# A change to a kernel

A Trainium2 kernel in raw Bass. Each change is traced through the code before it is run; then its result is given, and at the end why.

## The inputs

From the reference program:

~~~python
D_MODEL = 1024
BATCH = 1
SEQ = 256
DEPTH = 1
N_META = 16
BLOCK_Q = 128
EPS = 1e-6
MLA_HEADS = 8
MLA_Q_RANK = 256
MLA_KV_RANK = 256
MLA_NOPE_DIM = 64
MLA_ROPE_DIM = 32
MLA_V_DIM = 64
MLA_QK_DIM = MLA_NOPE_DIM + MLA_ROPE_DIM
ROPE_THETA = 10000.0
DIFF_HEADS = 4
DIFF_HEAD_DIM = 64
DIFF_V_DIM = 2 * DIFF_HEAD_DIM
DIFF_QK_WIDTH = DIFF_HEADS * 2 * DIFF_HEAD_DIM
DIFF_V_WIDTH = DIFF_HEADS * DIFF_V_DIM
NUM_BUCKETS = 32
MAX_DISTANCE = 128
_S1 = MLA_Q_RANK
_S2 = _S1 + MLA_KV_RANK
_S3 = _S2 + MLA_ROPE_DIM
_S4 = _S3 + DIFF_QK_WIDTH
_S5 = _S4 + DIFF_QK_WIDTH
IN_WIDTH = _S5 + DIFF_V_WIDTH
IN_SPLITS = (_S1, _S2, _S3, _S4, _S5)
MIX_WIDTH = MLA_HEADS * MLA_V_DIM + DIFF_V_WIDTH
PEER_HEADS = 8
PEER_N_KEYS = 128
PEER_N_EXPERTS = PEER_N_KEYS * PEER_N_KEYS
PEER_TOPK = 16
PEER_QUERY_DIM = 256
PEER_SUBKEY_DIM = PEER_QUERY_DIM // 2
PEER_CHUNK = 128
N_ATTN_HEADS = 8
HEAD_DIM = 64
ATTN_WIDTH = N_ATTN_HEADS * HEAD_DIM
N_CONV_GROUPS = 8
CONV_GROUP_DIM = 64
def setup_inputs(seed=0):
    out = dict(first_inputs(seed))
    for name, value in second_inputs(seed + 1).items():
        if name != "x":
            out[name + "_2"] = value
    return out
def setup_inputs(seed=0):
    import zlib
    import numpy as np
    out = dict(_drawn_inputs(seed))
    spreads = {}
    factors = {'mla_q_norm': 6.59,
     'mla_kv_norm': 6.169,
     'mla_qk_norm_q': 6.63,
     'mla_qk_norm_k': 6.446,
     'diff_q_norm': 2.882,
     'diff_k_norm': 3.148,
     'diff_subln': 7.587,
     'b_ada_2': 2.935,
     'norm1_g_2': 8.0,
     'norm2_g_2': 8.0,
     'b_merge_2': 22.513,
     'norm3_g_2': 64.0,
     'final_g_2': 7.941,
     'ffn_norm': 3.338,
     'w_attn_out_2': 3.8}
    for name, (base, spread) in spreads.items():
        noise = np.random.default_rng([zlib.crc32(name.encode()), seed]).standard_normal(out[name].shape)
        drawn = base * np.exp(spread * noise) if base else spread * noise
        out[name] = __import__('jax').numpy.asarray(drawn.astype(out[name].dtype))
    for name, factor in factors.items():
        out[name] = (out[name] * factor).astype(out[name].dtype)
    return out
~~~

## The kernel

This version passes the check below. Parts that the changes do not touch are left out, as marked.

~~~python
import math
from contextlib import ExitStack
import numpy as np
import concourse.bass as bass
from concourse import mybir
F32 = mybir.dt.float32
F32R = mybir.dt.float32r
U32 = mybir.dt.uint32
BF16 = mybir.dt.bfloat16
ACT = mybir.ActivationFunctionType
ALU = mybir.AluOpType
AX = mybir.AxisListType.X
P = 128
D = 1024
KD = D // P
SEQ, META = 256, 16
# ... lines 17 to 19 left out
QT = 2
# ... lines 21 to 23 left out
QK = NOPE + ROPE
HALF = ROPE // 2
DH, DD = 4, 64
# ... lines 27 to 38 left out
FF = 2816
FT = FF // P
SH, SD = 8, 64
CW = 512
class Signal:
    def __init__(self, sem):
        self.sem, self.sent = sem, 0
    def mark(self, ins):
        self.sent += 1
        ins.then_inc(self.sem, 1)
    def step(self, eng, ins):
        self.mark(ins)
        eng.wait_ge(self.sem, self.sent)
# ... lines 52 to 67 left out
def program(nc, t, out):
    ctx = ExitStack()
    with ctx:
        def sb(name, cols, dt=F32, rows=P):
# ... lines 72 to 74 left out
        def signal(name):
            return Signal(sem(name))
        RING, SLOT = 6, 2048
        hx = sb("hx", QT * D)[:].rearrange("p (t d) -> p t d", t=QT)
        ident = sb("ident", P)[:]
        ones = sb("ones", P)[:]
        eps = sb("eps", 1)[:]
# ... lines 82 to 85 left out
        stats = sb("stats", 128)[:]
# ... lines 87 to 91 left out
        lam = sb("lam", 4)[:]
# ... lines 93 to 188 left out
        buffer_of, use_of, before = [], [], []
# ... lines 190 to 224 left out
        nrm = area(arena, 2048, QT * D).rearrange("p (t d) -> p t d", t=QT)
# ... lines 226 to 228 left out
        gated_part = area(arena, 4096, 512)
        g_final = area(arena, 6656, D)
# ... lines 231 to 244 left out
        HI_AT = (7680, 9728, 11776, 13824, 17928, 19976)
        w_hi = [rounded(f"w_hi{i}", arena_at, HI_AT[i], SLOT) for i in range(RING)]
        w_lo = [rounded(f"w_lo{i}", ring_at, SLOT * i, SLOT) for i in range(RING)]
# ... lines 248 to 259 left out
        h_lo = rounded("h_lo", arena_at, 4608, 4 * SEQ).rearrange("p (b n) -> p b n", b=4)
        h_hi = rounded("h_hi", arena_at, 5632, 4 * SEQ).rearrange("p (b n) -> p b n", b=4)
# ... lines 262 to 264 left out
        quad = ctx.enter_context(nc.psum_tensor("quad", [P, 2048], F32))
        psum = [quad[:, 512 * i:512 * (i + 1)] for i in range(4)]
        quad_a = ctx.enter_context(nc.psum_tensor("quad_a", [P, 2048], F32))
# ... lines 268 to 293 left out
        consts, bias_ready = signal("consts"), signal("bias_ready")
        sums, roots = signal("sums"), signal("roots")
        dve, act = signal("dve"), signal("act")
        gains_ready, fill_ready = signal("gains_ready"), signal("fill_ready")
        xn_ready, c_row_ready = signal("xn_ready"), signal("c_row_ready")
        m_ready, p_ready = signal("m_ready"), signal("p_ready")
        a_ready, y_ready = signal("a_ready"), signal("y_ready")
        dk_ready, dq_ready = signal("dk_ready"), signal("dq_ready")
        head_ready = signal("head_ready")
        key_rope_in, heads_squared = signal("key_rope_in"), signal("heads_squared")
        scales_ready, pool_heads = signal("scales_ready"), signal("pool_heads")
        POOL_TURNS = (("k", 0), ("q", 1), ("k", 1))
        lam_sums, lam_exps = signal("lam_sums"), signal("lam_exps")
        stored = sem("stored")
        ld_wq = [sem(f"ld_wq{i}") for i in range(4)]
        ld_keys, ld_gffn = sem("ld_keys"), sem("ld_gffn")
        hn_ready, c_ready = signal("hn_ready"), signal("c_ready")
        ld_ada, ld_ada_bias = [sem(f"ld_ada{i}") for i in range(8)], sem("ld_ada_bias")
        gps, ada_used = signal("gps"), signal("ada_used")
# ... lines 313 to 319 stand in the diff
        rows_ld = [sem(f"rows_ld{i}") for i in range(BUFFERS)]
        rows_used = [sem(f"rows_used{i}") for i in range(BUFFERS)]
        n_ready = signal("n_ready")
        u_front, u_back = signal("u_front"), signal("u_back")
        flipped = signal("flipped")
        b_sums, b_roots = signal("b_sums"), signal("b_roots")
        w_ld = [sem(f"w_ld{i}") for i in range(RING)]
        gu_full, silu_ready, h_ready, down_done = (signal(n) for n in ("gu_full", "silu_ready", "h_ready", "down_done"))
        x_full, x_act, x_dve = signal("x_full"), signal("x_act"), signal("x_dve")
        z_full, z_free, e_ready, sp_ready, prob_ready = (signal(n) for n in ("z_full", "z_free", "e_ready", "sp_ready", "prob_ready"))
        masked = signal("masked")
        rows_hi, rows_lo = signal("rows_hi"), signal("rows_lo")
        log_ready, min_ready, conv_ready, merged_ready = (signal(n) for n in ("log_ready", "min_ready", "conv_ready", "merged_ready"))
        ld_final, out_ready = sem("ld_final"), signal("out_ready")
        hn_in_psum = signal("hn_in_psum")
        keys_picked, rows_spread = signal("keys_picked"), signal("rows_spread")
        acts_ready, gated, diag_ready = signal("acts_ready"), signal("gated"), signal("diag_ready")
# ... lines 337 to 355 left out
        d_jobs += [("wo", n, 0) for n in range(2)] + [("o", i) for i in (5, 6, 7)]
        d_jobs += [("hnT", 0, b) for b in range(2)] + [("yT", 1)] + [("wo", n, 1) for n in range(2)]
        a_jobs = [("c", tt) for tt in range(3)] + [("rope", tt) for tt in range(3)] + [("dk", tt) for tt in range(3)]
        a_jobs += [("dq", tt) for tt in range(QT)]
        for tt in range(3):
# ... lines 361 to 366 left out
        for i, (tt, g) in enumerate(STEPS):
            if 1 <= i < 5:
                a_jobs.append(("keysT", i - 1))
            if i + 1 in LATER:
                a_jobs += [(LATER[i + 1][0] + "T", LATER[i + 1][1], n) for n in range(2)]
            if i:
# ... lines 373 to 379 stand in the diff
        a_jobs += [("pq", 0, 2), ("pq", 0, 3), ("ps", 0, 2), ("ps", 0, 3)]
        a_jobs += [("hnT", 1, b) for b in range(2)]
        QUARTERS1 = (2, 0, 1, 3)
        for n in QUARTERS1:
            a_jobs += [("pq", 1, n), ("ps", 1, n)]
        d_at = {job: n for n, job in enumerate(d_jobs)}
        a_at = {job: n for n, job in enumerate(a_jobs)}
# ... lines 387 to 392 left out
        def full_bank(eng, job, at, lane, full):
            eng.wait_ge(full.sem, at[job] + 1)
            return bank_of(job, at, lane)
        norms, col = [], 0
        for names, n, width in ([[("x", tt) for tt in range(3)], 1, D], [[("c", tt) for tt in range(3)], 2, 256],
# ... lines 398 to 400 left out
            for name in names:
                norms.append((name, col, n, width))
# ... lines 403 to 411 left out
        x_at = {job: n for n, job in enumerate(x_jobs)}
# ... lines 413 to 416 left out
        def ffn_slot(f, parity, c):
            return (FIRST[f] + 3 * parity + c) % RING
# ... lines 419 to 460 left out
        def _(sp):
# ... lines 462 to 515 left out
            sp.wait_ge(d_full.sem, d_at["wo", 0, 1] + 1)
            load_query(3)
            def ffn_loads(f):
# ... lines 519 to 538 left out
                def steady(b, parity, c):
                    if c < 2:
                        sp.wait_ge(gu_full.sem, b * 2 + (f * FT - 2))
                    else:
                        sp.wait_ge(down_done.sem, b * 2 + (f * FT - 2))
# ... lines 544 to 549 left out
            def mix_slot_used(n):
                kind, m = MIX[n]
                job = {"in": ("in", m), "conv": ("ya", 2 * m + 1), "attn": ("yb", 2 * m + 1), "out": ("wo", 2 + m // 2)}[kind]
                sp.wait_ge(x_full.sem, x_at[job] + 1)
            ffn_loads(0)
            w_mix = {"in": t["w_mix_in_2"], "conv": t["w_conv_out_2"], "attn": t["w_attn_out_2"], "out": t["w_out_2"]}
            for n, (kind, m) in enumerate(MIX):
                if n < RING:
                    k = 3 * BLOCKS - RING + n
                    done = (k // 3 + 1) * 2
                    sp.wait_ge((gu_full if k % 3 < 2 else down_done).sem, done)
# ... lines 561 to 563 left out
                cols, width = (MIX_COLS[m], 256) if kind == "in" else (256 * m, 256) if kind == "out" else (512 * m, 512)
                slot = (MIX0 + n) % RING
                sp.dma_start(w_slots[slot].rearrange("p (k n) -> p k n", k=2048 // width), w[:, :, cols:cols + width]).then_inc(w_ld[slot], 16)
# ... lines 567 to 575 stand in the diff
            consts.step(pool, gp.memset(gain_rows, 1.0))
            consts.step(pool, gp.memset(ident, 0.0))
            consts.step(pool, gp.affine_select(out=ident, in_=ident, compare_op=ALU.not_equal, fill=1.0, base=0,
                                               pattern=[[-1, P]], channel_multiplier=1))
            consts.step(pool, gp.memset(ones, 1.0))
            consts.step(pool, gp.memset(eps, EPS))
# ... lines 582 to 587 left out
            def load_ada(*loads):
                for n in loads:
                    s, m, k = ADA[n]
                    buffer, i, _ = ada_place(n)
                    if n >= 8:
                        pool.wait_ge(ada_used.sem, n - (7 if n < ADA_HEAD else 3))
                    src = t["w_ada_2"][0, k * P:(k + 1) * P, (3 * s + m) * D:(3 * s + m + 1) * D]
                    gp.dma_start(buffer, src).then_inc(ld_ada[i], 16)
# ... lines 596 to 629 left out
            def final_scale(s):
                if s == 0:
                    pool.wait_ge(a_free.sem, a_at["ada", "columns"] + 1)
                else:
                    pool.wait_ge(ada_free.sem, len(ADA_JOBS) * (s - 1) + 1)
# ... lines 635 to 638 left out
            for n, (kind, at) in enumerate(ORDER):
# ... lines 640 to 647 left out
                elif n == 6:
                    pool.wait_ge(d_full.sem, d_at["wo", 1, 1] + 1)
                elif n == 8:
                    pool.wait_ge(hn_in_psum.sem, 1)
                elif n == 9:
                    pool.wait_ge(a_full.sem, a_at["ada", ADA_JOBS[-1]] + 1)
                elif 11 <= buffer_of[n] < 15:
                    pool.wait_ge(a_full.sem, a_at["pq", 1, 0] + 1)
                elif buffer_of[n] >= 15:
# ... lines 657 to 663 left out
                used(pool, n)
            begin_sums((1, 0), (1, 1), (1, 2), (2, 0))
            load_ada(*range(24, 56))
# ... lines 667 to 675 stand in the diff
            def root(name, rows=P):
                k, cols, width = norm_at[name]
                sc_e.wait_ge(sums.sem, k + 1)
                roots.mark(ac.activation(rstd[0:rows, cols], stats[0:rows, cols], ACT.Sqrt, bias=eps[0:rows], scale=1.0 / width))
            def evac(job, pairs, scale=1.0):
                bank = full_bank(sc_e, job, a_at, lane_a, a_full)
                for dst, src in pairs(bank):
                    last = ac.activation(dst, src, ACT.Copy, scale=scale)
# ... lines 684 to 688 left out
            ac.dma_start(w_slot[0], t["w_in"][0].rearrange("(k p) n -> p k n", p=P)[:, :, C_C:C_C + 512]).then_inc(ld_c, 16)
# ... lines 690 to 693 left out
            c_ready.mark(ac.activation(c_act, gains[:, GAIN["c_2"]:GAIN["c_2"] + KD], ACT.Silu))
# ... lines 695 to 737 left out
            def evac_heads(which, tt):
# ... lines 739 to 741 left out
                for n in range(2):
                    evac((which + "T", tt, n), lambda b: [(rows[0:QK, 4 * n:4 * n + 4, c:c + r], b[0:QK, 0:4 * r].rearrange("p (h n) -> p h n", h=4))],
                         scale=gains[0:QK, GAIN[gain]:GAIN[gain] + 1])
# ... lines 745 to 751 left out
            def evac_diff_heads():
                for tt in range(3):
                    r = ROWS[tt]
                    evac(("dkT", tt), lambda b: [(dkT[:, :, COL0[tt]:COL0[tt] + r], b[:, 0:4 * r].rearrange("p (h n) -> p h n", h=4))],
                         scale=gains[:, GAIN["diff_k_norm"]:GAIN["diff_k_norm"] + 1])
                for tt in range(QT):
                    evac(("dqT", tt), lambda b: [(dqT[:, :, P * tt:P * tt + P], b[:, :].rearrange("p (h n) -> p h n", h=4))],
                         scale=gains[:, GAIN["diff_q_norm"]:GAIN["diff_q_norm"] + 1])
# ... lines 760 to 767 left out
            for i, (tt, g) in enumerate(STEPS):
                nk = META + P * (tt + 1)
                sc_e.wait_ge(m_ready.sem, i + 1)
                for m in range(4):
                    last = ac.activation(probs[i % 4][:, m, 0:nk], probs[i % 4][:, m, 0:nk], ACT.Exp,
                                         bias=small[:, 16 * i + 4 + m:16 * i + 5 + m],
                                         accum_out=small[:, 16 * i + 8 + m:16 * i + 9 + m])
# ... lines 775 to 834 left out
            def round_slot(f):
                def split(i, parity, c):
                    slot = ffn_slot(f, parity, c)
                    sc_e.wait_ge(w_ld[slot], landed(f, i, parity, c))
                    ac.activation(w_hi[slot], w_slots[slot], ACT.Copy).then_inc(hi_ready.sem, 1)
                return split
            def turn_root(s, tt):
                sc_e.wait_ge(b_sums.sem, QT * s + tt + 1)
                col = slice(2 * s + tt, 2 * s + tt + 1)
                b_roots.mark(ac.activation(rstd[:, col], stats[:, col], ACT.Sqrt, bias=eps, scale=1.0 / D))
            def u_high(s, tt):
# ... lines 846 to 854 left out
                for k in range(4, 8):
                    last = ac.activation(uT[:, k, cols], psum[2 * tt + 1][:, (k - 4) * P:(k - 3) * P], ACT.Identity,
                                         scale=mod[:, s, 1, k:k + 1], bias=mod[:, s, 0, k:k + 1])
# ... lines 858 to 861 left out
            for group in range(QT * GROUPS):
# ... lines 863 to 881 left out
                if (turn, odd) == (4, 1):
                    sc_e.wait_ge(a_free.sem, len(a_jobs))
                    hn_in_psum.mark(ac.activation(hn_side[1], hn[1], ACT.Copy))
            def silu_part(f):
                def tile(j, c):
                    sc_e.wait_ge(gu_full.sem, j + (f * FT + 1))
                    if f or not isinstance(j, int) or j >= 2:
                        sc_e.wait_ge(h_ready.sem, j + (f * FT - 1))
                    ac.activation(silu[:, c % 2], psum[c][:, 0:SEQ], ACT.Silu).then_inc(silu_ready.sem, 1)
                each_block(ac, tile, round_slot(f), f)
# ... lines 892 to 898 stand in the diff
                    else:
                        ada_free.mark(ac.activation(gates[s][:, job * 512:(job + 1) * 512], bank[:, :], ACT.Copy, scale=(0.5, 1.0, 0.5)[s]))
            turn_root(0, 1)
            u_high(0, 1)
            silu_part(0)
            def round_mix(n):
                slot = mix_slot(n)
                sc_e.wait_ge(w_ld[slot], 16 * ((MIX0 + n) // RING + 1))
                if n == 15:
                    sc_e.wait_ge(conv_in.sem, 1)
# ... lines 909 to 918 stand in the diff
                if n:
                    sc_e.wait_ge(x_full.sem, n)
                round_mix(n + 2)
                sc_e.wait_ge(x_full.sem, n + 1)
                bank = psum[4 + n % 4]
# ... lines 924 to 927 left out
                if what in ("q", "k"):
                    last = ac.activation((sqT if what == "q" else skT)[:, 2 * m:2 * m + 2], two, ACT.Copy)
                elif what == "v":
                    last = ac.activation(sv_row[:, :, 256 * m:256 * m + 256], two, ACT.Copy)
                elif what in ("cb", "cc", "cx"):
                    last = ac.activation({"cb": cbT, "cc": ccT, "cx": cxT}[what][:, 2 * m:2 * m + 2], two, ACT.Copy)
                else:
                    for j in range(2):
                        k = 2 * ((n - 12) % 4) + j
                        col = GAIN["b_merge_2"] + (0 if what == "ga" else KD) + k
                        last = ac.activation((sgaT if what == "ga" else sgbT)[:, k], two[:, j], ACT.Sigmoid, bias=gains[:, col:col + 1])
# ... lines 939 to 961 left out
            rows_hi.mark(ac.activation(conv_hi, convT, ACT.Copy))
            x_out(IN - 1)
            sc_e.wait_ge(z_free.sem, len(z_jobs))
            rows_hi.mark(ac.activation(o_hi, oT, ACT.Copy))
            for n in range(22, 26):
                round_mix(n)
            for n in range(4):
                sc_e.wait_ge(merged_ready.sem, n + 1)
                chunk = slice(2 * n, 2 * n + 2)
                rows_hi.mark(ac.activation(merged_hi[:, chunk], sgaT[:, chunk], ACT.Copy))
                if n == 0:
                    round_mix(26)
            sc_e.wait_ge(x_full.sem, x_at["ya", 1] + 1)
            round_mix(27)
            ada_out(2, "columns")
            sc_e.wait_ge(x_full.sem, x_at["yb", 3] + 1)
            for c in range(2):
                round_slot(1)(0, 0, c)
# ... lines 980 to 987 stand in the diff
        def _(pe):
            te = nc.tensor
# ... lines 990 to 993 left out
            def flip(bank, at, src, rows, cols):
                return te.transpose(bank[0:cols, at:at + rows], src, ident[0:rows, 0:rows])
# ... lines 996 to 1007 left out
            def meta_quarters(bank, rows, rhs):
                for k, lhsT in enumerate(rows):
# ... lines 1010 to 1135 left out
            def scores(i):
                tt, g = STEPS[i]
                nk = META + P * (tt + 1)
                for m in range(4):
                    bank = d_bank(("s", i, m))
                    if g < 2:
                        h = 4 * g + m
                        ins = te.matmul(bank[:, 0:nk], qT[0:QK, h, P * tt:P * tt + P], kT[0:QK, h, 0:nk], start=True, stop=True)
                    else:
                        h, c = 2 * (g - 2) + m // 2, DD * (m % 2)
                        ins = te.matmul(bank[:, 0:nk], dqT[c:c + DD, h, P * tt:P * tt + P], dkT[c:c + DD, h, 0:nk], start=True, stop=True)
# ... lines 1147 to 1208 left out
            def over_partitions(bank, s, job):
                if job == "columns":
                    for col in range(2 * KD):
                        m, k = divmod(col, KD)
                        last = te.matmul(bank[:, col:col + 1], ada_sum[s][m][:, k * P:(k + 1) * P], ones[:, 0:1], start=True, stop=True)
                    return last
                return te.matmul(bank[:, :], ones, ada_sum[s][2][:, job * 512:(job + 1) * 512], start=True, stop=True)
# ... lines 1216 to 1245 left out
            def sum_group(group):
                tt, first = group // GROUPS, group % GROUPS * GB
                for slot in range(first, first + GB):
# ... lines 1249 to 1253 left out
                    for half in range(2):
                        cols = slice(512 * half, 512 * half + 512)
                        last = te.matmul(sum_side[tt][:, cols], diag[:, i % DIAGS], rows_of(n)[:, cols], start=(slot == pe_slots[0]),
                                         stop=(slot == pe_slots[-1]), skip_group_check=True)
                    last.then_inc(rows_used[buffer_of[n]], 1)
            pe.wait_ge(d_free.sem, len(d_jobs))
            for group in range(QT * GROUPS):
# ... lines 1261 to 1271 left out
                turn, half = divmod(group - QUERY1_AT, 2)
                if 1 <= turn <= 4 and half == 0:
                    key_scores(1, QUARTERS1[turn - 1])
                if 0 <= turn < 4:
                    query_half(QUARTERS1[turn], half)
# ... lines 1277 to 1286 stand in the diff
                        pe.wait_ge(h_ready.sem, j + (f * FT - 3))
                    parity = c // 2
                    for w in range(2):
                        if c % 2 == 0:
                            pe.wait_ge(lo_ready.sem, split_count(f, i * 2 + parity, w))
                        slot = ffn_slot(f, parity, w)
                        weight = [x.rearrange("p (k n) -> p k n", k=KD) for x in (w_hi[slot], w_lo[slot])]
                        for k in range(KD):
                            if isinstance(j, int) and j == 0 and w == 0 and k % 2 == 0:
                                u_chunk(2 * f, k // 2)
                            for n, (a, b) in enumerate(THREE):
                                last = te.matmul(psum[c][:, w * SEQ:(w + 1) * SEQ], weight[a][:, k, (c % 2) * P:(c % 2 + 1) * P], (u_hi, u_lo)[b][:, k],
                                                 start=(k == 0 and n == 0), stop=(k == KD - 1 and n == 2), skip_group_check=True)
                    last.then_inc(gu_full.sem, 1)
                def down(j, c, i, first=False):
                    pe.wait_ge(h_ready.sem, j + (f * FT + 1))
# ... lines 1303 to 1305 left out
                    slot = ffn_slot(f, parity, 2)
                    weight = [x.rearrange("p (j n) -> p j n", j=2) for x in (w_hi[slot], w_lo[slot])]
                    for tt in range(QT):
                        for m, (a, b) in enumerate(THREE):
                            for n in range(2):
                                last = te.matmul(psum[4 + 2 * tt + n][:, :], (h_hi, h_lo)[a][:, c, tt * P:(tt + 1) * P],
# ... lines 1312 to 1317 stand in the diff
                        pe.wait_ge(h_ready.sem, j + (f * FT + 1))
                        if c % 2 == 0:
                            pe.wait_ge(lo_ready.sem, split_count(f, j // 2, 2))
                        slot = ffn_slot(f, c // 2, 2)
                        weight = [x.rearrange("p (j n) -> p j n", j=2) for x in (w_hi[slot], w_lo[slot])]
                        for m, (a, b) in enumerate(THREE):
                            last = te.matmul(psum[4 + 2 * tt + n][:, :], (h_hi, h_lo)[a][:, c, tt * P:(tt + 1) * P],
                                             weight[b][:, c % 2, n * 512:(n + 1) * 512],
                                             start=False, stop=(j == FT - 1 and m == 2), skip_group_check=True)
                    if (tt, n) == (1, 1):
                        last.then_inc(down_done.sem, 4)
                    else:
                        last.then_inc(down_tile.sem, 1)
# ... lines 1331 to 1334 left out
                with te.Fori(1, 5) as i:
# ... lines 1336 to 1338 left out
                            down(i * 4 + (c - 2), c - 2, i)
                        else:
                            down(i * 4 + (c - 2), c + 2, i - 1)
# ... lines 1342 to 1356 stand in the diff
                n = x_at[job]
                if 4 <= n < 24:
                    pe.wait_ge(x_act.sem, n - 3)
                elif n >= 24:
                    pe.wait_ge(x_dve.sem, n - 23)
                return psum[4 + n % 4]
            def z_bank(job):
# ... lines 1364 to 1366 left out
                return psum[n % 4]
            def out_weights(n, chunks):
                pe.wait_ge(mix_lo_ready.sem, n + 1)
                return [x.rearrange("p (k n) -> p k n", k=chunks) for x in (mix_hi_of(n), w_lo[mix_slot(n)])]
            def mix_weights(n):
                pe.wait_ge(mix_lo_ready.sem, n + 1)
                return [x.rearrange("p (k n) -> p k n", k=KD) for x in (mix_hi_of(n), w_lo[mix_slot(n)])]
            def project_values(n, tt):
                w, u = mix_weights(n), (u_hi, u_lo)
                bank = bank_of(("in", n), x_at, psum[4:])
# ... lines 1377 to 1408 left out
            def attend(r):
                pe.wait_ge(masked.sem, r + 1)
                bank = z_bank(("o", r))
                for h in range(4):
                    c, at_ = SD * (h % 2), SEQ * (h // 2)
# ... lines 1414 to 1418 left out
            pe.wait_ge(ada_free.sem, len(ADA_JOBS))
# ... lines 1420 to 1443 left out
            for name, src, first in (("ya", (conv_hi, conv_lo), 20), ("yb", (o_hi, o_lo), 22)):
                pe.wait_ge(rows_lo.sem, 1 if name == "ya" else 2)
                for n in range(4):
                    w = out_weights(first + n // 2, 4)
                    bank = x_bank((name, n))
                    for a in range(2):
                        col = (n % 2) * 256 + a * P
                        for k in range(4):
                            for m, (i, j) in enumerate(THREE):
                                last = te.matmul(bank[:, a * SEQ:(a + 1) * SEQ], w[i][:, k, col:col + P], src[j][:, k],
                                                 start=(k == 0 and m == 0), stop=(k == 3 and m == 2))
                    x_full.mark(last)
            modulation(2, "columns")
            pe.wait_ge(rows_lo.sem, 6)
# ... lines 1458 to 1463 stand in the diff
                            last = te.matmul(bank[:, n * 256:(n + 1) * 256], rows_[i][:, k, tt * P:(tt + 1) * P], w[j][:, k],
                                             start=(k == 0 and m == 0), stop=(k == KD - 1 and m == 2))
                x_full.mark(last)
            for half in range(2):
                mixed_out(0, half)
            mixed_out(1, 0)
# ... lines 1470 to 1475 stand in the diff
        def _(ve):
            v = nc.vector
            def take(job):
                return full_bank(ve, job, d_at, lane_d, d_full)
            def step(ins):
                dve.step(ve, ins)
            def sum_squares(name, src, rows=P):
# ... lines 1483 to 1487 left out
                sums.step(ve, v.tensor_reduce(stats[0:rows, cols], sq, AX, ALU.add))
# ... lines 1489 to 1493 left out
            for tt in range(3):
                r = ROWS[tt]
                src = hx[:, tt] if tt < QT else hm
                ve.wait_ge(ld_x[tt], 16)
                sums.step(ve, v.tensor_tensor_reduce(out=tmp[0:r], in0=src[0:r], in1=src[0:r], scale=1.0, scalar=0.0,
# ... lines 1499 to 1505 left out
            def sum_ada(count):
                for _ in range(count):
                    n = ada_next[0]
                    s, m, k = ADA[n]
                    if n == 0:
                        ve.wait_ge(c_ready.sem, 1)
                    if (s, m) not in ada_at:
                        ve.wait_ge(ld_ada_bias, 16 * (3 if s == 0 else 7 if s == 1 or m == 0 else 9))
                    else:
                        ve.wait_ge(ada_used.sem, ada_at[s, m] + 1)
                    buffer, i, landed_at = ada_place(n)
                    ve.wait_ge(ld_ada[i], landed_at)
                    ada_used.mark(v.scalar_tensor_tensor(out=ada_sum[s][m], in0=buffer, scalar=c_act[:, k:k + 1], in1=ada_sum[s][m],
                                                         op0=ALU.mult, op1=ALU.add))
                    ada_next[0], ada_at[s, m] = n + 1, n
# ... lines 1521 to 1543 left out
            for tt in range(3):
# ... lines 1545 to 1548 left out
                for j in range(2):
                    ins = v.tensor_tensor_reduce(out=tmp[0:r, 256 * j:256 * j + 256], in0=src[:, j], in1=src[:, j], scale=1.0, scalar=0.0,
# ... lines 1551 to 1647 left out
            def masked_scores(i):
# ... lines 1649 to 1652 left out
                for m in range(4):
                    bank = take(("s", i, m))
                    add = mask[:, tt, 0:nk] if g < 2 else bias[:, 2 * (g - 2) + m // 2, tt, 0:nk]
# ... lines 1656 to 1660 left out
            def weighted(i):
# ... lines 1662 to 1669 left out
                else:
                    step(v.tensor_scalar(z, rz, lam[:, 0:1], -1.0, ALU.mult, ALU.mult))
                    for m in maps(g):
                        step(v.tensor_scalar(p4[:, m, 0:nk], p4[:, m, 0:nk], rz[:, m:m + 1], None, ALU.mult))
                        ins = v.scalar_tensor_tensor(out=p4[:, m, 0:nk], in0=p4[:, m + 1, 0:nk], scalar=z[:, m + 1:m + 2],
# ... lines 1675 to 1716 left out
            def lo_slot(f):
                def split(i, parity, c):
                    slot = ffn_slot(f, parity, c)
                    ve.wait_ge(hi_ready.sem, split_count(f, i * 2 + parity, c))
                    v.tensor_tensor(w_lo[slot], w_slots[slot], w_hi[slot].bitcast(F32), ALU.subtract).then_inc(lo_ready.sem, 1)
                return split
            def turn_sum(s, tt):
                junk = part if (s, tt) == (0, 1) else area(arena, 0, D)
# ... lines 1725 to 1738 stand in the diff
                step(v.reciprocal(col, col))
                if s < 3:
# ... lines 1741 to 1747 stand in the diff
                ve.wait_ge(flipped.sem, 2 * turn + 1)
                for k in range(4):
                    last = v.tensor_scalar(uT[:, k, cols], psum[2 * tt][:, k * P:(k + 1) * P], mod[:, s, 1, k:k + 1], mod[:, s, 0, k:k + 1],
                                           ALU.mult, ALU.add)
                    if k % 2:
                        u_front.mark(last)
                for j in range(4):
                    ve.wait_ge((u_front if j < 2 else u_back).sem, 2 * turn + j % 2 + 1)
                    ve.wait_ge(u_hi_ready.sem, 4 * turn + j + 1)
                    chunk = slice(2 * j, 2 * j + 2)
                    u_split.mark(v.tensor_tensor(u_lo[:, chunk, cols], uT[:, chunk, cols], u_hi[:, chunk, cols].bitcast(F32), ALU.subtract))
# ... lines 1759 to 1798 left out
            def row_of(dst, nh):
                full, some = hits[:, 0:nh], halved[:, 0:nh]
# ... lines 1801 to 1838 left out
            def dot_rows(tt, slots):
                for slot in slots:
                    n = set_of("u", tt, slot)
                    landed_set(ve, n)
                    v.tensor_tensor_reduce(out=rows_of(n), in0=rows_of(n), in1=hn_side[tt], scale=1.0, scalar=0.0, op0=ALU.mult,
                                           op1=ALU.add, accum_out=dots[tt][:, slot:slot + 1]).then_inc(rows_used[buffer_of[n]], 1)
# ... lines 1845 to 1850 left out
            def add_row(tt, slot):
# ... lines 1852 to 1856 left out
                v.scalar_tensor_tensor(out=hx[:, tt], in0=rows_of(n), scalar=gate[tt][:, slot:slot + 1], in1=hx[:, tt],
                                       op0=ALU.mult, op1=ALU.add).then_inc(rows_used[buffer_of[n]], 1)
# ... lines 1859 to 1870 left out
            ve.wait_ge(a_full.sem, a_at["ada", ADA_JOBS[-1]] + 1)
# ... lines 1872 to 1905 left out
            def split_mix(*slots):
                for n in slots:
                    ve.wait_ge(mix_hi_ready.sem, n + 1)
                    slot = mix_slot(n)
                    mix_lo_ready.mark(v.tensor_tensor(w_lo[slot], w_slots[slot], mix_hi_of(n).bitcast(F32), ALU.subtract))
            def add_gated(bank, s, tt, cols):
                w = cols.stop - cols.start
                step(v.tensor_tensor(gated_part[:, 0:w], bank, gates[s][:, cols], ALU.mult))
                return v.tensor_tensor(hx[:, tt, cols], hx[:, tt, cols], gated_part[:, 0:w], ALU.add)
            def ffn_rows(f):
                def tile(j, c):
                    ve.wait_ge(silu_ready.sem, j + (f * FT + 1))
                    if f or not isinstance(j, int) or j >= 4:
                        ve.wait_ge(down_done.sem, j + (f * FT - 3))
                    order = j * 2 + (2 * f * FT)
                    v.tensor_tensor(hT[:, c], silu[:, c % 2], psum[c][:, SEQ:], ALU.mult).then_inc(h_order.sem, 1)
                    ve.wait_ge(h_order.sem, order + 1)
                    v.tensor_copy(h_hi[:, c], hT[:, c]).then_inc(h_order.sem, 1)
                    ve.wait_ge(h_order.sem, order + 2)
                    v.tensor_tensor(h_lo[:, c], hT[:, c], h_hi[:, c].bitcast(F32), ALU.subtract).then_inc(h_ready.sem, 1)
                def tile_and_sums(j, c):
# ... lines 1927 to 1934 stand in the diff
                    if (tt, n) == (1, 1):
                        ve.wait_ge(down_done.sem, (f + 1) * FT)
                    else:
                        ve.wait_ge(down_tile.sem, 3 * f + 2 * tt + n + 1)
                    step(add_gated(psum[4 + 2 * tt + n][:, :], 2 * f, tt, slice(n * 512, (n + 1) * 512)))
                    half_sum(s, tt, n)
                if f:
                    ve.wait_ge(ada_free.sem, 2 * len(ADA_JOBS))
                else:
                    split_mix(0)
# ... lines 1945 to 1958 stand in the diff
            ffn_rows(0)
            def scores_out(r):
                for h in range(4):
                    ve.wait_ge(z_full.sem, z_at["z", r, h] + 1)
                    bank = psum[z_at["z", r, h] % 4]
# ... lines 1964 to 1971 left out
            def softplus(r):
                ve.wait_ge(e_ready.sem, r + 1)
                v.tensor_tensor(zlog, zlog, zx, ALU.subtract)
                step(v.tensor_tensor(zsp, zsp, zx, ALU.add))
                sp_ready.mark(seen_only(zsp))
            def logs(r):
                for h in range(4):
                    ve.wait_ge(z_full.sem, z_at["rem", r, h] + 1)
                    bank = psum[z_at["rem", r, h] % 4]
# ... lines 1981 to 1986 left out
            def heads_out(r):
                ve.wait_ge(z_full.sem, z_at["o", r] + 1)
                z_free.mark(v.tensor_copy(oT[:, 2 * r:2 * r + 2], psum[z_at["o", r] % 4][:, :].rearrange("p (a n) -> p a n", a=2)))
            last = v.memset(vT[:, :, 0:2], 0.0)
            step(last)
            for n in range(2, 6):
                split_mix(n)
                sum_ada(1)
            scores_out(0)
            split_mix(6)
            softplus(0)
            split_mix(7)
            logs(0)
            split_mix(8)
            masks(0)
            split_mix(9, 10)
            heads_out(0)
            scores_out(1)
            split_mix(11)
            sum_ada(2)
# ... lines 2007 to 2019 stand in the diff
                for a in (1, 2):
                    step(v.scalar_tensor_tensor(out=convT[:, k], in0=vT[:, k, a:a + SEQ], scalar=tap[a], in1=convT[:, k], op0=ALU.mult, op1=ALU.add))
# ... lines 2022 to 2026 left out
            split_mix(17)
            for k in range(2, 4):
# ... lines 2029 to 2039 stand in the diff
                x_dve.step(ve, v.tensor_tensor(gate_, gate_, two, ALU.mult))
            ve.wait_ge(x_act.sem, IN)
            for n in range(4):
# ... lines 2043 to 2053 stand in the diff
                merged_ready.mark(v.tensor_tensor(sgaT[:, chunk], sgaT[:, chunk], sgbT[:, chunk], ALU.add))
                if n == 0:
                    split_mix(25)
                else:
                    before = slice(2 * n - 2, 2 * n)
                    low_rows(n + 2, merged_lo[:, before], sgaT[:, before], merged_hi[:, before])
            low_rows(6, merged_lo[:, 6:8], sgaT[:, 6:8], merged_hi[:, 6:8])
            split_mix(26, 27)
            for c in range(2):
                lo_slot(1)(0, 0, c)
            ve.wait_ge(ada_free.sem, len(ADA_JOBS))
            def mixed_rows(tt, half):
                job = ("wo", 2 * tt + half)
                ve.wait_ge(x_full.sem, x_at[job] + 1)
                step(add_gated(psum[4 + x_at[job] % 4][:, :], 1, tt, slice(half * 512, (half + 1) * 512)))
                half_sum(2, tt, half)
            for half in range(2):
                mixed_rows(0, half)
# ... lines 2072 to 2078 stand in the diff
_INS = ['x', 'meta_tokens', 'rel_bias', 'attn_norm', 'w_in', 'mla_q_norm', 'mla_w_uq', 'mla_kv_norm', 'mla_w_ukv',
        'mla_qk_norm_q', 'mla_qk_norm_k', 'diff_q_norm', 'diff_k_norm', 'diff_lambda_q1', 'diff_lambda_k1',
        'diff_lambda_q2', 'diff_lambda_k2', 'diff_subln', 'w_out', 'ffn_norm', 'peer_w_query', 'peer_sub_keys',
# ... lines 2082 to 2099 left out
~~~

## The check

Each version is built for the chip and then run in the instruction-level simulator with its race detector on. The run must end, and the outputs must be finite and agree with the reference within bounds. A version can fail by a data race, a semaphore race, a deadlock, NaN or inf, wrong values, a read of memory that it has not written, or a refusal by the build. The simulator fills memory that was never written with NaN and refuses most reads of bytes that still belong to an earlier tile.

## Change 1, to the kernel above

~~~diff
--- before.py
+++ after.py
@@ -313,7 +313,7 @@
         ada_full, ada_free, mod_ready = (signal(n) for n in ("ada_full", "ada_free", "mod_ready"))
         hi_ready, lo_ready = signal("hi_ready"), signal("lo_ready")
         mix_hi_ready, mix_lo_ready, conv_in = signal("mix_hi_ready"), signal("mix_lo_ready"), signal("conv_in")
-        down_tile = signal("down_tile")
+        down_tile, out_half = signal("down_tile"), signal("out_half")
         rdiag = [gain_rows, lam_in.rearrange("p v d -> p (v d)")[:, 0:P]]
         u_hi_ready, u_split, h_order = signal("u_hi_ready"), signal("u_split"), signal("h_order")
         bests, softs, routed = signal("bests"), signal("softs"), signal("routed")
@@ -373,7 +373,7 @@
                 a_jobs += [("pT", i - 1, m) for m in maps(STEPS[i - 1][1])]
         a_jobs += [("pT", 7, m) for m in maps(STEPS[7][1])]
         ADA_JOBS = ("columns", 0, 1)
-        ADA_BANK = {"columns": 2, 0: 3, 1: 2}
+        ADA_BANK = {1: {"columns": 2, 0: 3, 1: 2}, 2: {"columns": 2, 0: 4, 1: 5}}
         for n in range(2):
             a_jobs += [("pq", 0, n), ("ps", 0, n)]
         a_jobs += [("ada", job) for job in ADA_JOBS]
@@ -567,9 +567,11 @@
             ffn_loads(1)
             sp.dma_start(g_final, t["final_g_2"].unsqueeze(0).to_broadcast([P, D])).then_inc(ld_final, 16)
             for tt in range(QT):
-                sp.wait_ge(out_ready.sem, tt + 1)
-                sp.dma_start(out[0, tt * P:(tt + 1) * P], nrm[:, tt]).then_inc(stored, 16)
-            sp.wait_ge(stored, 16 * QT)
+                for half in range(2):
+                    cols = slice(512 * half, 512 * half + 512)
+                    sp.wait_ge(out_ready.sem, 2 * tt + half + 1)
+                    sp.dma_start(out[0, tt * P:(tt + 1) * P, cols], nrm[:, tt, cols]).then_inc(stored, 16)
+            sp.wait_ge(stored, 16 * 2 * QT)
         @block.gpsimd
         def _(pool):
             gp = nc.gpsimd
@@ -667,9 +669,8 @@
             final_scale(1)
             pool.wait_ge(ada_full.sem, len(ADA_JOBS))
             begin_sums((2, 1), (2, 2))
-            load_ada(*range(56, 68))
+            load_ada(*range(56, 72))
             final_scale(2)
-            load_ada(*range(68, 72))
         @block.scalar
         def _(sc_e):
             ac = nc.scalar
@@ -892,7 +893,7 @@
             def ada_out(s, *jobs):
                 for job in jobs:
                     n = ADA_JOBS.index(job)
-                    bank = psum[ADA_BANK[job]]
+                    bank = psum[ADA_BANK[s][job]]
                     sc_e.wait_ge(ada_full.sem, len(ADA_JOBS) * (s - 1) + n + 1)
                     if job == "columns":
                         ada_free.mark(ac.activation(mod[:, s, 0:2], bank[:, 0:2 * KD].rearrange("p (m k) -> p m k", m=2), ACT.Copy))
@@ -909,10 +910,11 @@
                 mix_hi_ready.mark(ac.activation(mix_hi_of(n), w_slots[slot], ACT.Copy))
             for n in range(2):
                 round_mix(n)
-            ada_out(1, *ADA_JOBS[:2])
+            ac.activation(lam[:, 3:4], eps, ACT.Sqrt)
+            ada_out(1, "columns")
             turn_root(1, 0)
-            ada_out(1, ADA_JOBS[2])
             u_high(1, 0)
+            ada_out(1, 0, 1)
             turn_root(1, 1)
             u_high(1, 1)
             def x_out(n):
@@ -980,8 +982,8 @@
             for tt in range(QT):
                 turn_root(2, tt)
                 u_high(2, tt)
+            ada_out(2, 0, 1)
             silu_part(1)
-            ada_out(2, 0, 1)
             for tt in range(QT):
                 turn_root(3, tt)
         @block.tensor
@@ -1277,10 +1279,10 @@
             THREE = ((0, 0), (0, 1), (1, 0))
             def modulation(s, *jobs):
                 pe.wait_ge(ada_used.sem, ada_count(s, jobs == ("columns",)))
-                for n, job in enumerate(jobs):
-                    if n == 2:
+                for job in jobs:
+                    if job == 1:
                         pe.wait_ge(ada_free.sem, len(ADA_JOBS) * (s - 1) + 1)
-                    ada_full.mark(over_partitions(psum[ADA_BANK[job]], s, job))
+                    ada_full.mark(over_partitions(psum[ADA_BANK[s][job]], s, job))
             def ffn(f):
                 def up(j, c, i):
                     if f or not isinstance(j, int) or j >= 4:
@@ -1312,6 +1314,19 @@
                                                  weight[b][:, c % 2, n * 512:(n + 1) * 512],
                                                  start=first and m == 0, stop=False, skip_group_check=True)
                     last.then_inc(down_done.sem, 1)
+                def last_quarters():
+                    for quarter in range(2):
+                        cols = slice(512 + 256 * quarter, 768 + 256 * quarter)
+                        for j in range(FT - 4, FT):
+                            c = j % 4
+                            slot = ffn_slot(f, c // 2, 2)
+                            weight = [x.rearrange("p (j n) -> p j n", j=2) for x in (w_hi[slot], w_lo[slot])]
+                            for m, (a, b) in enumerate(THREE):
+                                last = te.matmul(psum[7][:, 256 * quarter:256 * quarter + 256], (h_hi, h_lo)[a][:, c, P:2 * P],
+                                                 weight[b][:, c % 2, cols], start=False, stop=(j == FT - 1 and m == 2), skip_group_check=True)
+                        if quarter == 0:
+                            out_half.mark(last)
+                    last.then_inc(down_done.sem, 4)
                 def last_downs(tt, n):
                     for j in range(FT - 4, FT):
                         c = j % 4
@@ -1342,15 +1357,17 @@
                 for j in (20, 21):
                     up(j, j % 4, 5)
                 pe.wait_ge(h_ready.sem, f * FT + 20)
-                if f:
-                    modulation(2, 0, 1)
                 for n in range(2):
                     last_downs(0, n)
                 if not f:
-                    modulation(1, *ADA_JOBS)
+                    modulation(1, "columns")
+                last_downs(1, 0)
+                if f:
+                    last_quarters()
+                else:
                     flips(1, 0)
-                for n in range(2):
-                    last_downs(1, n)
+                    last_downs(1, 1)
+                    modulation(1, 0, 1)
             flips(0, 1)
             ffn(0)
             def x_bank(job):
@@ -1458,6 +1475,8 @@
             def mixed_out(tt, half):
                 bank = x_bank(("wo", 2 * tt + half))
                 for n in range(2):
+                    if (tt, half, n) == (1, 1, 1):
+                        out_half.mark(last)
                     w, rows_ = out_weights(24 + 2 * half + n, KD), (merged_hi, merged_lo)
                     for k in range(KD):
                         for m, (i, j) in enumerate(THREE):
@@ -1470,6 +1489,7 @@
             pe.wait_ge(ada_free.sem, len(ADA_JOBS) + 1)
             flips(2, 0)
             mixed_out(1, 1)
+            modulation(2, 0, 1)
             flips(2, 1)
             ffn(1)
         @block.vector
@@ -1725,14 +1745,26 @@
                 col = 2 * s + tt
                 b_sums.step(ve, v.tensor_tensor_reduce(out=junk, in0=hx[:, tt], in1=hx[:, tt], scale=1.0, scalar=0.0, op0=ALU.mult, op1=ALU.add,
                                                        accum_out=stats[:, col:col + 1]))
+            def part_sum(s, tt, cols, at_):
+                step(v.tensor_tensor_reduce(out=gated_part[:, 0:cols.stop - cols.start], in0=hx[:, tt, cols], in1=hx[:, tt, cols], scale=1.0,
+                                            scalar=0.0, op0=ALU.mult, op1=ALU.add, accum_out=stats[:, at_:at_ + 1]))
             def half_sum(s, tt, half):
-                cols = slice(512 * half, 512 * half + 512)
                 col = 2 * s + tt
                 at_ = col + 100 * half
-                step(v.tensor_tensor_reduce(out=gated_part, in0=hx[:, tt, cols], in1=hx[:, tt, cols], scale=1.0, scalar=0.0,
-                                            op0=ALU.mult, op1=ALU.add, accum_out=stats[:, at_:at_ + 1]))
+                part_sum(s, tt, slice(512 * half, 512 * half + 512), at_)
                 if half:
                     b_sums.mark(v.tensor_tensor(stats[:, col:col + 1], stats[:, col:col + 1], stats[:, at_:at_ + 1], ALU.add))
+            def quarters_out(bank, gate_of, s, full, count):
+                col = 2 * s + 1
+                for quarter in range(2):
+                    ve.wait_ge(*((out_half.sem, s - 1) if quarter == 0 else (full.sem, count)))
+                    cols = slice(512 + 256 * quarter, 768 + 256 * quarter)
+                    step(add_gated(bank[:, 256 * quarter:256 * quarter + 256], gate_of, 1, cols))
+                    part_sum(s, 1, cols, col + 100 + 8 * quarter)
+                    ins = v.tensor_tensor(stats[:, col:col + 1], stats[:, col:col + 1], stats[:, col + 100 + 8 * quarter:col + 101 + 8 * quarter], ALU.add)
+                    if quarter == 0:
+                        step(ins)
+                b_sums.mark(ins)
             def turn_scale(s, tt):
                 ve.wait_ge(b_roots.sem, QT * s + tt + 1)
                 col = rstd[:, 2 * s + tt:2 * s + tt + 1]
@@ -1741,7 +1773,10 @@
                     n_ready.mark(v.tensor_scalar(rdiag[tt], ident, col, None, ALU.mult))
                     return
                 ve.wait_ge(ld_final, 16)
-                out_ready.mark(v.scalar_tensor_tensor(out=nrm[:, tt], in0=hx[:, tt], scalar=col, in1=g_final, op0=ALU.mult, op1=ALU.mult))
+                for half in range(2):
+                    cols = slice(512 * half, 512 * half + 512)
+                    out_ready.mark(v.scalar_tensor_tensor(out=nrm[:, tt, cols], in0=hx[:, tt, cols], scalar=col, in1=g_final[:, cols],
+                                                          op0=ALU.mult, op1=ALU.mult))
             def u_parts(s, tt):
                 turn, cols = QT * s + tt, slice(tt * P, (tt + 1) * P)
                 ve.wait_ge(mod_ready.sem, s + 1)
@@ -1927,8 +1962,6 @@
                     tile(j, c)
                     if f == 0 and j >= 2:
                         sum_ada(2 if j % 5 in (0, 2, 4) else 1)
-                    elif f and 2 <= j < 18 and j % 2 == 0:
-                        sum_ada(1)
                 each_block(v, tile_and_sums, lo_slot(f), f, written=True)
                 s = 2 * f + 1
                 def rows_out(tt, n):
@@ -1945,14 +1978,16 @@
                 for n in range(2):
                     rows_out(0, n)
                 turn_scale(s, 0)
-                if f == 0:
-                    split_mix(1)
-                    u_parts(1, 0)
-                for n in range(2):
-                    rows_out(1, n)
+                rows_out(1, 0)
+                if f:
+                    quarters_out(psum[7], 2, s, down_done, 2 * FT)
+                    turn_scale(s, 1)
+                    return
+                u_parts(1, 0)
+                rows_out(1, 1)
                 turn_scale(s, 1)
-                if f == 0:
-                    u_parts(1, 1)
+                split_mix(1)
+                u_parts(1, 1)
             turn_sum(0, 1)
             turn_scale(0, 1)
             u_parts(0, 1)
@@ -2007,13 +2042,16 @@
             split_mix(12)
             softplus(1)
             split_mix(13)
+            sum_ada(1)
             ve.wait_ge(x_act.sem, 12)
             conv_in.step(ve, v.tensor_tensor(vT[:, :, 2:], ccT, cxT, ALU.mult))
             split_mix(14)
+            sum_ada(1)
             logs(1)
             masks(1)
             split_mix(15, 16)
             heads_out(1)
+            sum_ada(1)
             def conv_taps(k):
                 tap = [gains[:, conv_row + 4 * a + k:conv_row + 4 * a + k + 1] for a in range(3)]
                 step(v.tensor_scalar(convT[:, k], vT[:, k, 0:SEQ], tap[0], None, ALU.mult))
@@ -2029,11 +2067,13 @@
                 conv_taps(k)
             conv_ready.mark(v.tensor_tensor(convT, convT, cbT, ALU.mult))
             split_mix(18)
-            sum_ada(1)
+            sum_ada(2)
             split_mix(19)
             low_rows(1, conv_lo, convT, conv_hi)
-            split_mix(20, 21)
+            split_mix(20)
             sum_ada(1)
+            split_mix(21)
+            sum_ada(2)
             def gated_rows(name, n, gate_):
                 ve.wait_ge(x_full.sem, x_at[name, n] + 1)
                 two = psum[4 + x_at[name, n] % 4][:, :].rearrange("p (a n) -> p a n", a=2)
@@ -2043,11 +2083,13 @@
                 gated_rows("ya", n, sgaT[:, 2 * n:2 * n + 2])
                 if n == 0:
                     split_mix(22)
+                    sum_ada(1)
                 elif n == 1:
                     low_rows(2, o_lo, oT, o_hi)
                     split_mix(23)
                 elif n == 2:
                     split_mix(24)
+                    sum_ada(1)
             for n in range(4):
                 chunk = slice(2 * n, 2 * n + 2)
                 gated_rows("yb", n, sgbT[:, chunk])
@@ -2072,7 +2114,7 @@
             turn_scale(2, 0)
             mixed_rows(1, 0)
             u_parts(2, 0)
-            mixed_rows(1, 1)
+            quarters_out(psum[7], 1, 2, x_full, x_at["wo", 3] + 1)
             turn_scale(2, 1)
             u_parts(2, 1)
             ffn_rows(1)
~~~

### Trace

1. The hunks, in order.
 - `out_half` signal is added.
 - `ADA_BANK` becomes a map per s: s=2 puts jobs 0 and 1 in banks 4 and 5.
 - The sync engine stores `nrm` in four halves, waiting `out_ready` 1..4 and `stored` 64.
 - Pool loads 56..71 ahead of `final_scale(2)`.
 - Scalar: `ada_out` uses the new map; a Sqrt into `lam[:, 3:4]` is added; `ada_out(1, 0, 1)` moves after `u_high(1, 0)`; `ada_out(2, 0, 1)` moves before `silu_part(1)`.
 - PE: `modulation` waits on job 1; `last_quarters` is added on bank 7; the tail of `ffn` is reordered; `out_half.mark` is added in `mixed_out`; `modulation(2, 0, 1)` moves before `flips(2, 1)`.
 - Vector: `part_sum`, `quarters_out`, half-width `turn_scale` output, moved `sum_ada` calls, `split_mix(1)` later, `quarters_out` for s=2 and s=3.

2. Output stores. Vector marks `out_ready` twice per row tile, giving 1, 2 for tt=0 and 3, 4 for tt=1. Sync waits for `2 * tt + half + 1`, so 1, 2, 3, 4. Each store adds 16, and 16 * 2 * 2 = 64 is the final wait. Columns 0:512 and 512:1024 match on both sides. This closes.

3. Do the `sum_ada` counts still reach 72? Removed in `ffn_rows(1)`: even j from 2 to 16, eight sums. Added: 1 after `split_mix(13)`, 1 after `split_mix(14)`, 1 after `heads_out(1)`, 1 more after `split_mix(18)`, 2 more around 20 and 21, 1 at ya n=0, 1 at ya n=2. That is eight. Pool load 71 waits `ada_used` >= 68, and vector reaches 68 without needing load 71. `final_scale(2)` follows these loads and waits `ada_free` >= 4; all printed sums precede `u_parts(2, 0)`, so no cycle appears.

4. Banks 4 and 5 for s=2. `x_bank` waits `x_dve` n-23 from n=24, so ya is 20..23, yb 24..27 and wo 28..31. Hence wo 0..3 sit in banks 4, 5, 6, 7. Does `modulation(2, 0, 1)` overwrite banks 4 and 5 before vector has read wo 0 and 1? Vector runs `mixed_rows(0, 0)` and `(0, 1)`, both stepped, then `turn_scale(2, 0)`, which marks `n_ready` on `rdiag[0]`. PE issues `flips(2, 0)`, the consumer of that diagonal, before `mixed_out(1, 1)`; its wait is among the lines left out, while the printed producer has `n_ready` as its only signal. Job 1 additionally waits `ada_free` >= 4. Reads come first.

5. Do the downs of `ffn(1)` overwrite banks 4 and 5 before scalar copies the gates? `down` waits `h_ready` >= FT+1, made by a vector tile that waits `silu_ready` >= FT+1. The silu stands after `ada_out(2, 0, 1)` on scalar, whose queue the Trainium skill's PSUM page calls strict FIFO. The ordering holds. Vector's `ada_free` >= 6 before its last rows is retained, so `gates[2]` is complete.

6. Tail of `ffn(0)`. PE: `last_downs(0, 0/1)`, columns in bank 2, `last_downs(1, 0)`, `flips(1, 0)` in banks 0 and 1, `last_downs(1, 1)`, gates in banks 3 and 2. The wait for `h_ready` >= 22 in `last_downs(0, 0)` frees banks 0..3. Vector's `rows_out(1, 0)` wants `down_tile` 3, issued before `flips(1, 0)`. `rows_out(1, 1)` wants `down_done` 22, issued after the flips, whose input came from `turn_scale(1, 0)`. Scalar supplies root (1, 0) after only the columns job. `ada_out(1, 0, 1)` reads banks 3 and 2; the later `pe.wait_ge(ada_free.sem, len(ADA_JOBS))` protects them. `split_mix(1)` comes before `u_parts(1, 1)`, so PE cannot be left in a cycle. No deadlock.

7. Sqrt into `lam[:, 3:4]`: lam has four columns, the operand is SBUF, fp32, one column, and eps was written at the start. No printed reader of column 3 remains at this point.

8. Statistics columns. For s=2 col is 5: 105 and 113; for s=3 col is 7: 107 and 115, all inside 128. Each part sum and the first add are stepped, and `b_sums` gets one mark per (s, tt). `gated_part` is reused only behind steps. Values are the same sum in three pieces.

9. `last_quarters`: rows P:2P, weight columns 512:768 and 768:1024 into bank columns 0:256 and 256:512, j = 18..21, `start=False`. Coverage equals `last_downs(1, 1)`. `down_done` rises by 4 to 44, and vector waits 2 * FT = 44. `out_half` is 1 from `mixed_out` and 2 here; vector waits s - 1 = 1, then 2. The counts match.

10. What does the partial signal permit? In `mixed_out(1, 1)` the bank is 4 + 31 % 4 = 7. The n=0 matmuls fill columns 0:256, then `out_half.mark(last)` is attached to the last of them. PE then waits only `mix_lo_ready` 28 (`out_weights(27, KD)`) and issues 24 matmuls for each row tile group into `bank[:, 256:512]`, bank 7 still. Vector, with `out_half` >= 1 met, executes `add_gated(bank[:, 0:256], ...)`, whose first instruction reads `psum[7][:, 0:256]` on all 128 partitions.

11. Does anything keep that read apart from the n=1 writes? PE does not wait on vector's read between n=0 and n=1. `split_mix(26, 27)` was done by vector before `mixed_rows`, so `mix_lo_ready` 28 gives no delay. Vector's wait covers only n=0. Bytes are disjoint, yet the Trainium skill's PSUM page states that a TensorE write and a VectorE read in one bank and 32-partition quadrant at the same time collide even at disjoint columns, and that guarding must be by bank. All four quadrants are shared here.

12. The same pattern in `ffn(1)`: after quarter 0, `out_half` reaches 2, and PE proceeds with 4 * 3 = 12 matmuls into `psum[7][:, 256:512]` while vector reads `psum[7][:, 0:256]`. No wait orders them either. By contrast, the printed up tiles make vector read `psum[c][:, SEQ:]` only after `silu_ready`, so sharing a bank is serialised there.

13. Correction to step 10: the n=1 pass is KD * 3 = 24 matmuls in total for tt=1, not per group. The window stays long enough for the vector read to fall inside it unless vector is late.

14. Weighing: counts, deadlock candidates, gate banks and stores close. The open access is vector's read of half of bank 7 against PE's writes of the other half, first at `quarters_out(psum[7], 1, 2, ...)`. It is unordered on every schedule. The forecast is a PSUM bank conflict reported as a race; the remaining chance of a pass is that only overlapping bytes are compared.

Verdict before the run: it fails with a data race (chance of passing: 32 in 100).

### Result

The version failed with a data race.

~~~text
PsumBankConflict: PSUM bank conflict (core 0): DVE READ(quad_a) and the earlier PE WRITE(quad_a) both use PSUM bank 7, partitions 0-31, and nothing orders them: the earlier instruction is PE instruction #4023 and engine DVE is only synchronized with PE instructions through #3999.
Prior Instruction I-8107 :  PE Matmult out=[dt.float32@quad_a_set+1792:[[2048, 128], [1, 256]]] in=[dt.float32r@mix_hi_h_65_set+1792:[[2048, 128], [1, 256]], dt.float32r@merged_lo_76_set+1920:[[2048, 128], [1, 128]]] start_tensor_calc=False stop_tensor_calc=True tile_size=(128, 128) tile_position=(0, 0)  update:S[x_full]++1
Current Instruction I-11537 : DVE TensorTensor wait:S[out_half]>=1 out=[dt.float32@arena_set+4096:[[34848, 128], [1, 256]]] in=[dt.float32@quad_a_set+1536:[[2048, 128], [1, 256]], dt.float32@arena_set+26144:[[34848, 128], [1, 256]]] op=AluOpType.mult  update:S[dve]++1
~~~

## Trying a fix

Steps 10 to 12 found it: I-11537 is the quarter-0 bank 7 read, waiting only `out_half` >= 1; I-8107 is the last n=1 write, marking `x_full`. Bank 2 is free for `wo` 3; `ffn(1)`, accumulating wholly in bank 7, needs a read-done signal: `x_dve`, continued.

~~~diff
--- before.py
+++ after.py
@@ -1327,4 +1327,5 @@
                         if quarter == 0:
                             out_half.mark(last)
+                            pe.wait_ge(x_dve.sem, 11)
                     last.then_inc(down_done.sem, 4)
                 def last_downs(tt, n):
@@ -1477,4 +1478,5 @@
                 for n in range(2):
                     if (tt, half, n) == (1, 1, 1):
+                        bank = psum[2]
                         out_half.mark(last)
                     w, rows_ = out_weights(24 + 2 * half + n, KD), (merged_hi, merged_lo)
@@ -1755,10 +1757,10 @@
                 if half:
                     b_sums.mark(v.tensor_tensor(stats[:, col:col + 1], stats[:, col:col + 1], stats[:, at_:at_ + 1], ALU.add))
-            def quarters_out(bank, gate_of, s, full, count):
+            def quarters_out(banks, gate_of, s, full, count):
                 col = 2 * s + 1
                 for quarter in range(2):
                     ve.wait_ge(*((out_half.sem, s - 1) if quarter == 0 else (full.sem, count)))
                     cols = slice(512 + 256 * quarter, 768 + 256 * quarter)
-                    step(add_gated(bank[:, 256 * quarter:256 * quarter + 256], gate_of, 1, cols))
+                    x_dve.step(ve, add_gated(banks[quarter][:, 256 * quarter:256 * quarter + 256], gate_of, 1, cols))
                     part_sum(s, 1, cols, col + 100 + 8 * quarter)
                     ins = v.tensor_tensor(stats[:, col:col + 1], stats[:, col:col + 1], stats[:, col + 100 + 8 * quarter:col + 101 + 8 * quarter], ALU.add)
@@ -1981,5 +1983,5 @@
                 rows_out(1, 0)
                 if f:
-                    quarters_out(psum[7], 2, s, down_done, 2 * FT)
+                    quarters_out((psum[7], psum[7]), 2, s, down_done, 2 * FT)
                     turn_scale(s, 1)
                     return
@@ -2115,5 +2117,5 @@
             mixed_rows(1, 0)
             u_parts(2, 0)
-            quarters_out(psum[7], 1, 2, x_full, x_at["wo", 3] + 1)
+            quarters_out((psum[7], psum[2]), 1, 2, x_full, x_at["wo", 3] + 1)
             turn_scale(2, 1)
             u_parts(2, 1)
~~~

Bank 2's columns are read before `ada_free` reaches 4, which PE awaits before `flips(2, 0)`; `flips(2, 1)` likely needs the later `n_ready`. The eight `gated_rows` calls leave `x_dve` at 8; s=2 adds 9 and 10, and 11 follows the bank 7 read in `ffn(1)`. Vector needs only `out_half` 2 there, already issued, so no cycle appears. Unprinted placement of the early `gates[2]` write remains the main risk. Chance of passing: 80 in 100.

The patched version passed the check.

The run bears out the cause at the reported place, where the second quarter now goes to bank 2. The `x_dve` wait closes the second site, in `ffn(1)`, which the printed code shows but no message reported; neither edit was tested alone, and the patched version was not run on a chip. The patch cures the fault and keeps the overlap at s=2. In `ffn(1)` PE's second quarter now waits for the first quarter's add into `hx`, slightly more than the bank 7 read needs. `flips(2, 1)` rested on a left-out wait, marked likely.

## Why change 1 failed

The bytes are disjoint. The deciding rule, given by the message and the Trainium skill's PSUM page, is ordering by bank and 32-partition quadrant. Before the change `mixed_rows(1, 1)` waited `x_full` for the whole bank.

The fault is also one that a chip meets whenever the accesses overlap, which they can here (not run): the PSUM page measured PE write against VectorE read at disjoint columns as an error, with colliding reads mostly returning wrong data.

The trace in hindsight. Steps 10 and 11 decided it. Step 10 says "24 matmuls for each row tile group"; the total is 24, as step 13 already corrects and as #4023 less #3999 confirms.

The result settles the doubt in step 14 whether "only overlapping bytes are compared": the checker goes by bank.

Step 12's second site comes later in the program and is not in the message. The patched version keeps `last_quarters` and orders its second quarter after vector's read.

Step 3's `ada_used` threshold for load 71, step 4's consumer wait in `flips(2, 0)` and step 7's absence of readers rest on left-out lines. The patched version keeps those edits and passes.

To carry over. When a signal is moved to the middle of a PSUM bank's matmuls so that a reader can start on the finished columns, check whether the remaining matmuls write the same bank and quadrants; disjoint columns do not separate the two engines.
